# A change to a kernel

A Trainium2 kernel in Tile. Each change is traced through the code before it is run; then its result is given, and at the end why.

## The inputs

From the reference program:

~~~python
D_MODEL = 2048
BATCH = 1
SEQ = 256
DEPTH = 1
RET_HEADS = 4
RET_QK_DIM = 64
RET_V_DIM = 128
RET_WIDTH = RET_HEADS * RET_V_DIM
RET_CHUNK = 128
RET_COLS = 2 * RET_HEADS * RET_QK_DIM + 2 * RET_WIDTH
RWKV_HEADS = 8
RWKV_HEAD_DIM = 64
RWKV_WIDTH = RWKV_HEADS * RWKV_HEAD_DIM
RWKV_DECAY_RANK = 96
RWKV_A_RANK = 96
RWKV_GATE_RANK = 256
RWKV_GN_EPS = 64e-5
RWKV_COLS = 3 * RWKV_WIDTH + RWKV_DECAY_RANK + RWKV_A_RANK + RWKV_GATE_RANK
MOBA_HEADS = 8
MOBA_HEAD_DIM = 128
MOBA_WIDTH = MOBA_HEADS * MOBA_HEAD_DIM
MOBA_BLOCK = 256
MOBA_TOPK = 3
MOBA_Q_CHUNK = 32
MOBA_COLS = 3 * MOBA_WIDTH
NEG_INF = -1e30
MIX_WIDTH = RET_WIDTH + RWKV_WIDTH + MOBA_WIDTH
IN_COLS = RET_COLS + RWKV_COLS + MOBA_COLS
D_FF = 5632
CONV_WIDTH = 3
NORM_EPS = 1e-6
kernel_name = "hybrid_retention_rwkv7_moba_convffn_trunk"
_drawn_inputs = setup_inputs
def setup_inputs(seed: int = 0) -> dict:
    key = jax.random.key(seed)
    ks = jax.random.split(key, 24)
    D, L = D_MODEL, DEPTH
    f32 = jnp.float32
    def nrm(k, shape, scale):
        return jax.random.normal(k, shape, f32) * scale
    ratio = (jnp.arange(RWKV_WIDTH, dtype=f32) / (RWKV_WIDTH - 1)) ** 0.85
    return {
        "x": nrm(ks[0], (BATCH, SEQ, D), 1.0),
        "c": nrm(ks[1], (BATCH, D), 1.0),
        "w_in": nrm(ks[2], (L, D, IN_COLS), D ** -0.5),
        "w_out": nrm(ks[3], (L, MIX_WIDTH, D), MIX_WIDTH ** -0.5),
        "rwkv_mu": jax.random.uniform(ks[4], (L, RWKV_COLS), f32),
        "rwkv_w0": (-6.5 + 5.0 * ratio)[None, :] + nrm(ks[5], (L, RWKV_WIDTH), 0.1),
        "rwkv_w_up": nrm(ks[6], (L, RWKV_DECAY_RANK, RWKV_WIDTH), 0.1 * RWKV_DECAY_RANK ** -0.5),
        "rwkv_a0": nrm(ks[7], (L, RWKV_WIDTH), 0.1),
        "rwkv_a_up": nrm(ks[8], (L, RWKV_A_RANK, RWKV_WIDTH), RWKV_A_RANK ** -0.5),
        "rwkv_g_up": nrm(ks[9], (L, RWKV_GATE_RANK, RWKV_WIDTH), RWKV_GATE_RANK ** -0.5),
        "rwkv_k_k": 0.85 + nrm(ks[10], (L, RWKV_WIDTH), 0.05),
        "rwkv_k_a": 1.0 + nrm(ks[11], (L, RWKV_WIDTH), 0.05),
        "rwkv_r_k": -0.04 + nrm(ks[12], (L, RWKV_HEADS, RWKV_HEAD_DIM), 0.1),
        "rwkv_ln_w": 1.0 + nrm(ks[13], (L, RWKV_WIDTH), 0.05),
        "rwkv_ln_b": nrm(ks[14], (L, RWKV_WIDTH), 0.02),
        "w_ffn_up": nrm(ks[15], (L, D, 2 * D_FF), D ** -0.5),
        "ffn_conv_w": nrm(ks[16], (L, CONV_WIDTH, 2 * D_FF), CONV_WIDTH ** -0.5),
        "ffn_conv_b": nrm(ks[17], (L, 2 * D_FF), 0.02),
        "w_ffn_down": nrm(ks[18], (L, D_FF, D), D_FF ** -0.5),
        "w_ada": nrm(ks[19], (L, D, 6 * D), 0.5 * D ** -0.5),
        "b_ada": nrm(ks[20], (L, 6 * D), 0.02),
        "norm_mix": 1.0 + nrm(ks[21], (L, D), 0.05),
        "norm_ffn": 1.0 + nrm(ks[22], (L, D), 0.05),
        "norm_final": 1.0 + nrm(ks[23], (D,), 0.05),
    }
def setup_inputs(seed=0):
    import zlib
    import numpy as np
    out = dict(_drawn_inputs(seed))
    spreads = {}
    factors = {'rwkv_w_up': 64.0,
     'rwkv_a0': 8.0,
     'rwkv_k_k': 200.0,
     'rwkv_k_a': 8.0,
     'rwkv_ln_w': 64.0,
     'rwkv_ln_b': 200.0,
     'ffn_conv_b': 27.508,
     'norm_mix': 3.893,
     'norm_ffn': 10.114}
    for name, (base, spread) in spreads.items():
        noise = np.random.default_rng([zlib.crc32(name.encode()), seed]).standard_normal(out[name].shape)
        drawn = base * np.exp(spread * noise) if base else spread * noise
        out[name] = __import__('jax').numpy.asarray(drawn.astype(out[name].dtype))
    for name, factor in factors.items():
        out[name] = (out[name] * factor).astype(out[name].dtype)
    return out
~~~

## The kernel

This version passes the check below. Parts that the changes do not touch are left out, as marked.

~~~python
import math
import numpy as np
import concourse.bass as bass
import concourse.tile as tile
from concourse import mybir
F32 = mybir.dt.float32
F32R = mybir.dt.float32r
I32 = mybir.dt.int32
AF = mybir.ActivationFunctionType
OP = mybir.AluOpType
AX = mybir.AxisListType
T = 256
D = 2048
NF = 16
DFF = 5632
NP = DFF // 128
EPS = 1e-6
GN_EPS = 64e-5
S_TILES = [12, 13, 14, 15, 4, 5, 6, 7]
W_TILES = [0, 1, 2, 3, 8, 9, 10, 11]
R_TILES = list(range(16, 28))
M_TILES = list(range(28, 52))
VISITS = (28, 12, 14)
UP_BEGUN = (22, 8, 4)
def spread(*lists):
    keyed = [((i + 0.5) / len(a), n, x) for n, a in enumerate(lists) for i, x in enumerate(a)]
    return [x for _, _, x in sorted(keyed, key=lambda v: v[:2])]
def weight_order():
    order = {}
    def build(m, visits, nk):
        left = {}
        out = []
        for t, ks in visits:
            n = left.get(t, nk)
            left[t] = n - len(ks)
            part = (3 if left[t] == 0 else 0) if n == nk else (2 if left[t] == 0 else 1)
            out += [(t, k, k == ks[0], k == ks[-1], part) for k in ks]
        assert not any(left.values())
        order[m] = out
    out, done = [], {}
    def visit(t, upto):
        a = done.get(t, 0)
        done[t] = upto
        if upto > a:
            part = 3 if upto - a == NF else 0 if a == 0 else 2 if upto == NF else 1
            out.extend((t, k, k == a, k == upto - 1, part) for k in range(a, upto))
    for f in range(4):
        out += [(t, f, f == 0, False, 3) for t in S_TILES] + [(t, f, f == 0, f == 3, 0) for t in W_TILES]
    for t in W_TILES:
        done[t] = 4
    others = R_TILES + M_TILES
    n1, m2, m3 = VISITS
    phases = [[(t, 4) for t in spread(others[:12], others[12:n1])],
              spread([(t, 8) for t in others[n1:]], [(t, 8) for t in others[:m2]]),
              [(t, 12) for t in W_TILES + others[:m3]]]
    for g, visits in enumerate(phases):
        for i in range(4):
            f = 4 * g + 4 + i
            n = len(visits)
            for t, k in visits[n * i // 4:n * (i + 1) // 4]:
                visit(t, k)
            out += [(t, f, False, f == NF - 1, 3) for t in S_TILES]
    for t in W_TILES + others:
        visit(t, NF)
    order["in"] = out
    K = lambda a, b: list(range(4 * a, 4 * b))
    early, rest = K(0, 1) + K(2, 3), K(3, 4)
    build("out", [(t, early) for t in range(8)] + [(t, early + rest) for t in range(8, NF)]
          + [(t, rest + K(1, 2)) for t in range(8)] + [(t, K(1, 2)) for t in range(8, NF)], NF)
    pairs = []
    n = 0
    for b in UP_BEGUN:
        pairs.append(list(range(n, n + b)))
        n += b
    v = [(t, K(0, g + 1)) for g in range(3) for i in pairs[g] for t in (i, NP + i)]
    whole = list(range(n, NP))
    last = spread(*pairs) + whole
    for i in last:
        g = next((g for g in range(3) if i in pairs[g]), -1)
        v += [(t, K(g + 1, 4)) for t in (i, NP + i)]
    build("up", v, NF)
    build("down", [(t, last) for t in range(NF)], NP)
    return order, {i: n for n, i in enumerate(last)}
ORDER, RANK = weight_order()
VEC = {}
# ... lines 86 to 91 left out
NVEC = _n
CST = {}
_n = 0
for _name, _w in (("ident", 128), ("mean", 1), ("one", 1), ("sel", 2), ("d16", 2), ("par", 2), ("blk", 128),
                  ("mask", 256), ("ndist", 256)):
    CST[_name] = (_n, _w)
    _n += _w
NCST = _n
def constants():
    c = np.zeros((128, NCST), np.float64)
    p = np.arange(128)[:, None]
    i = np.arange(128)[None, :]
    def put(name, a):
        o, w = CST[name]
        c[:, o:o + w] = a
    put("ident", p == i)
    put("blk", p // 64 == i // 64)
    same = p // 32 == i // 32
    put("mask", np.concatenate([same & (p < i), same & (p <= i)], 1))
    own = np.where(p >= i, -(p - i), -1e30)
    put("ndist", np.concatenate([-(128 + p - i), own], 1))
    put("mean", 1.0 / D)
    put("one", 1.0)
    put("sel", p // 64 == np.arange(2)[None, :])
    put("d16", (p % 32) // 16 == np.arange(2)[None, :])
    put("par", p % 2 == np.arange(2)[None, :])
    dec = np.zeros((128, 4, 256))
    j = np.arange(128)[:, None]
    t = np.arange(256)[None, :]
    for h in range(4):
        lg = math.log1p(-(2.0 ** (-5 - h)))
        dec[:, h] = np.where(t >= j, np.exp(lg * np.maximum(t - j, 0)), 0.0) * 64 ** -0.5
    return c.astype(np.float32), dec.reshape(128, -1).astype(np.float32)
ADA = {"mix_shift": 0, "mix_gain": 16, "g1": 32, "ffn_shift": 48, "ffn_gain": 64, "g2": 80}
RAWB, EXTRA, CONVB, AHEAD = 3, 2, 3, 2
LATE_ADA = (16, 4, 4, 2, 0, 7, 9, 6)
EARLY = 6
WAITS = (8, 20, 24)
TASKS = 5
LEAD = ((112, 0), (145, 8), (152, 6), (164, 4), (172, 3), (186, 1))
def trunk(tc, A):
    nc = tc.nc
    V, S, PE, G = nc.vector, nc.scalar, nc.tensor, nc.gpsimd
    from contextlib import ExitStack
    ctx = ExitStack()
    def pool(name, bufs, **kw):
        return ctx.enter_context(tc.tile_pool(name=name, bufs=bufs, **kw))
    const = pool("const", 1)
    arena = pool("arena", 30)
    stream = pool("stream", 1)
    small = pool("small", 1)
    region = ctx.enter_context(ExitStack())
    extra = region.enter_context(tc.tile_pool(name="extra", bufs=EXTRA))
    mixer, tail = [], []
    def new_stage(pools, name, **kw):
        region.close()
        pools.append(region.enter_context(tc.tile_pool(name=name, reuse_waits="tile", **kw)))
    psum = pool("psum", 1, space=bass.MemoryType.PSUM)
    count = [0]
    def nm(s):
        count[0] += 1
        return f"{s}{count[0]}"
    def s4(name, dt=F32):
        return arena.tile([128, 4, T], dt, tag="s4", name=nm(name))
    def s2(name, dt=F32):
        return mixer[0].tile([128, 512], dt, tag="s2", name=nm(name), bufs=5)
    def s1(name, dt=F32):
        return mixer[0].tile([128, T], dt, tag="s1", name=nm(name), bufs=7)
    def tiny(name, w, dt=F32, bufs=4):
        return small.tile([128, w], dt, tag=f"t{w}", name=nm(name), bufs=bufs)
    alive = [0]
    def done(n=1):
        alive[0] -= n
    def bank(name="bg"):
        alive[0] += 1
        return psum.tile([128, 512], F32, tag="bg", name=nm(name), bufs=4)
    def flat(ap):
        return ap.rearrange("p a b -> p (a b)")
    def rsqrt(x, w):
        y = tiny("rsy", w)
        a = tiny("rsa", w)
        yi = y.bitcast(I32)
        V.tensor_scalar(yi, x.bitcast(I32), 1, None, op0=OP.logical_shift_right)
        V.tensor_scalar(yi, yi, -1.0, float(0x5F3759DF), op0=OP.mult, op1=OP.add)
        for _ in range(3):
            V.scalar_tensor_tensor(a, y, -0.5, y, op0=OP.mult, op1=OP.mult)
            V.tensor_tensor(a, a, x, op=OP.mult)
            V.scalar_tensor_tensor(y, a, 1.5, y, op0=OP.add, op1=OP.mult)
        return y
    cst = const.tile([128, NCST], F32, name="cst")
    vec = const.tile([128, NVEC], F32, name="vec")
    vsplit, csplit = VEC["cw0"][0], CST["blk"][0]
    S.dma_start(vec[:, 0:vsplit], A["vec"][:, 0:vsplit])
    S.dma_start(cst[:, 0:csplit], A["cst"][:, 0:csplit])
    def K(name, a=0, b=None):
        o, w = CST[name]
        return cst[:, o + a:o + (w if b is None else b)]
    def vv(name, i=0, n=1):
        o, _ = VEC[name]
        return vec[:, o + i:o + i + n]
    ident = K("ident")
    XT = [s4("x") for _ in range(4)]
    for g in range(4):
        nc.sync.dma_start(XT[g], A["xT"][:, 4 * g:4 * g + 4, :])
    def mix(a, b):
        out = []
        n = max(len(a), 1)
        j = 0
        for i, x in enumerate(a):
            out.append(x)
            want = (i + 1) * len(b) // n
            out += b[j:want]
            j = want
        return out + b[j:]
    def ada(kind, fs):
        return [("ada", p, f) for f in fs for p in ((kind,) if kind[0] == "g" else (kind + "_shift", kind + "_gain"))]
    blk = {m: [("w", m, b) for b in range(len(ORDER[m]) // 16)] for m in ORDER}
    win, out, up, down = (blk[m] for m in ("in", "out", "up", "down"))
    def begun(m, f):
        return next(n for n, o in enumerate(ORDER[m]) if o[1] >= f) // 16
    stream_items = []
    for f in range(4):
        stream_items += ada("mix", [f]) + win[f:f + 1]
    cut = [begun("in", f) for f in range(4, NF)]
    for f in range(4, NF):
        part = win[4 if f == 4 else cut[f - 5]:cut[f - 4]]
        stream_items += mix(part[:-1], ada("mix", [f])) + part[-1:]
    n_extra = len(stream_items)
    n_lead = len(stream_items) + len(win) - cut[-1] + 16
    late = ada("g1", range(NF)) + ada("ffn", range(NF))
    cut_up = [begun("up", 4 * g) for g in range(4)]
    parts = [(win[cut[-1]:], 0)] + [(out[n:n + 5], 0) for n in range(0, 20, 5)]
    parts += [(up[cut_up[g]:cut_up[g + 1]], 2) for g in range(3)]
    for n, (part, after) in zip(LATE_ADA, parts):
        n_part = len(part) - after
        stream_items += mix(part[:n_part], late[:n]) + part[n_part:]
        late = late[n:]
    cut = cut_up
    stream_items += mix(up[cut[3]:-2], ada("g2", range(4))) + up[-2:]
    stream_items += mix(down[:30], ada("g2", range(4, NF))) + down[30:]
    raws = []
    kinds = []
    chunks = []
    loaded = [0]
    consumed = [0]
    def lead():
        c = len(chunks)
        return next((n for end, n in LEAD if c < end), 0)
    def place(it):
        n = loaded[0]
        held = [kinds[i] for i in range(consumed[0], n)]
        if it[0] == "w" and n >= n_lead and held.count("arena") < lead():
            return "arena", [flat(s4("raw")) for _ in range(2)]
        if held.count("raw") + held.count("extra") < RAWB + EXTRA * (n < n_extra):
            if n < n_extra and n % 5 in (1, 3):
                return "extra", [extra.tile([128, 2048], F32, tag="raw", name=nm("raw"))]
            return "raw", [stream.tile([128, 2048], F32, tag="raw", name=nm("raw"), bufs=RAWB)]
        return None
    def pump():
        while loaded[0] < len(stream_items):
            it = stream_items[loaded[0]]
            got = place(it)
            if got is None:
                return
            kinds.append(got[0])
            raws.append(got[1])
            src = A["w_" + it[1]][it[2]] if it[0] == "w" else A["w_ada"][ADA[it[1]] + it[2]]
            w = 2048 // len(got[1])
            for i, r in enumerate(got[1]):
                nc.sync.dma_start(r, src[:, w * i:w * i + w])
            loaded[0] += 1
            if loaded[0] == 9:
                nc.sync.dma_start(cst[:, csplit:], A["cst"][:, csplit:])
                nc.sync.dma_start(vec[:, vsplit:], A["vec"][:, vsplit:])
    pump()
    silu_c = const.tile([128, 16], F32, name="silu_c")
    S.activation(silu_c, vv("c", 0, 16), AF.Silu)
    cb = const.tile([128, D], F32, name="cb")
    def ybank(name):
        return psum.tile([128, 512], F32, tag="y", name=nm(name), bufs=1)
    def mean_square(x):
        acc = None
        for g in range(4):
            sq = s4("sq")
            S.activation(sq, x[g], AF.Square)
            if acc is None:
                acc = sq
            else:
                V.tensor_tensor(acc, acc, sq, op=OP.add)
        V.tensor_tensor(acc[:, 0:2], acc[:, 0:2], acc[:, 2:4], op=OP.add)
        V.tensor_tensor(acc[:, 0], acc[:, 0], acc[:, 1], op=OP.add)
        ms = ybank("ms")
        for h in range(2):
            PE.matmul(ms[:, h:h + 1], acc[:, 0, 128 * h:128 * h + 128], K("mean"), start=(h == 0), stop=True,
                      skip_group_check=True)
        return ms
    def norm_bcast(ms, name):
        m = tiny("m", 2)
        V.tensor_scalar(m, ms[:, 0:2], EPS, None, op0=OP.add)
        r = rsqrt(m, 2)
        out = ybank(name)
        for h in range(2):
            PE.matmul(out[:, 128 * h:128 * h + 128], r[:, h:h + 1].to_broadcast([128, 128]), ident,
                      start=True, stop=True)
        return out
    XN = {"mix": XT}
    RS = {}
    def norm_scale(ms, kind):
        ps = norm_bcast(ms, "rs")
        RS[kind] = small.tile([128, T], F32, tag="rs", name="rs_" + kind)
        S.copy(RS[kind], ps[:, 0:T])
    ms = mean_square(XT)
    for g in range(4):
        ps = psum.tile([128, 512], F32, tag="bg", name=nm("cb"), bufs=4)
        for j in range(4):
            PE.matmul(ps[:, 128 * j:128 * j + 128], silu_c[:, 4 * g + j:4 * g + j + 1].to_broadcast([128, 128]), ident,
                      start=True, stop=True)
        S.copy(cb[:, 512 * g:512 * g + 512], ps)
    norm_scale(ms, "mix")
    mod = {n: const.tile([128, NF], F32, name=f"mod_{n}") for n in ADA}
    bias1 = const.tile([128, 96], F32, name="bias1")
    V.tensor_scalar(bias1, vv("b_ada", 0, 96), 1.0, None, op0=OP.add)
    H = {}
    known = {}
    def ada_block(p, f, raw):
        m = mod[p][:, f:f + 1]
        V.scalar_tensor_tensor(raw, raw, 1.0, cb, op0=OP.mult, op1=OP.mult, accum_out=m)
        if p[-4:] == "gain":
            V.scalar_tensor_tensor(m, m, bias1[:, ADA[p] + f:ADA[p] + f + 1], vv("norm_" + p[:3], f), op0=OP.add,
                                   op1=OP.mult)
            known[p[:3]] = f + 1
            if p[:3] in XN:
                h_tile(p[:3], f)
        else:
            V.tensor_tensor(m, m, vv("b_ada", ADA[p] + f), op=OP.add)
    def split(g, sl, src):
        if g not in MX:
            MX[g] = s4("mxhi", F32R), s4("mxlo", F32R)
        hi, lo = (flat(x)[:, sl] if isinstance(sl, slice) else x[:, :, sl[0]] for x in MX[g])
        S.copy(hi, src)
        V.tensor_tensor(lo, src, hi.bitcast(F32), op=OP.subtract)
    def h_tile(kind, f):
        g, j = f // 4, f % 4
        if g not in H:
            H[g] = s4("hhi", F32R), s4("hlo", F32R)
        hi, lo = H[g]
        gain, shift = (mod[kind + n][:, f:f + 1] for n in ("_gain", "_shift"))
        xn = small.tile([128, T], F32, tag="xn", name=nm("xn"), bufs=2)
        V.scalar_tensor_tensor(xn, XN[kind][g][:, j], gain, RS[kind], op0=OP.mult, op1=OP.mult)
        S.activation(hi[:, j], xn, AF.Identity, bias=shift)
        V.scalar_tensor_tensor(lo[:, j], xn, shift, hi[:, j].bitcast(F32), op0=OP.add, op1=OP.subtract)
    hooks = {}
    pos = [0]
    half_of = [0]
    def convert_until(c):
        while len(chunks) <= c and pos[0] < len(stream_items):
            it = stream_items[pos[0]]
            raw = raws[pos[0]]
            if it[0] == "ada":
                ada_block(it[1], it[2], raw[0])
            else:
                half = half_of[0]
                hi = stream.tile([128, 8, 128], F32R, tag="hi", name=nm("hi"), bufs=CONVB)
                lo = stream.tile([128, 8, 128], F32R, tag="lo", name=nm("lo"), bufs=CONVB)
                src = raw[half] if len(raw) == 2 else raw[0][:, 1024 * half:1024 * half + 1024]
                S.copy(flat(hi), src)
                V.tensor_tensor(flat(lo), src, flat(hi).bitcast(F32), op=OP.subtract)
                chunks.append((it[1], 16 * it[2] + 8 * half, hi, lo))
                half_of[0] = 1 - half
                if half_of[0]:
# ... lines 362 to 369 left out
    def group_tile(t):
        g = t // 4
        if g not in proj:
            proj[g] = s4(f"proj{g}_")
        return proj[g][:, t % 4]
    moba_tiles = {}
    def evac_in(t, part, ps):
        if t < 28:
            dst = group_tile(t)
            if ps.shape[-1] == 512:
                dst = proj[t // 4][:, t % 4:t % 4 + 2].rearrange("p a b -> p (a b)")
        else:
            if t // 4 not in moba_tiles:
                moba_tiles[t // 4] = s4("mb")
            dst = moba_tiles[t // 4][:, t % 4]
        if part in (0, 3):
            S.copy(dst, ps)
        else:
            V.tensor_tensor(dst, ps, dst, op=OP.add)
        if part == 2:
            if t == W_TILES[-1]:
                first_task[0] = (rwkv(), 0)
            if t == R_TILES[-1]:
                tasks.append((retention(), 0))
                hold.add(0)
            if t >= 28 and t % 3 == 0:
                tasks.append((moba((t - 28) // 3), 2))
    MX = {}
    finished = set()
    def retention():
# ... lines 400 to 405 left out
        ss = const.tile([128, 8], F32, name="ret_ss")
        O = s4("ret_o")
        Ov = O.rearrange("p a b -> p (a b)").rearrange("p (a b) -> p a b", a=8)
        yield 2
        for h in range(4):
            pb = slice(64 * (h % 2), 64 * (h % 2) + 64)
            q, k = q2k2[pb, h // 2], q2k2[pb, 2 + h // 2]
            sc = bank("ret_s")
            PE.matmul(sc[:, 0:256], k[:, 0:128], q, start=True, stop=True)
            PE.matmul(sc[:, 256:384], k[:, 128:256], q[:, 128:256], start=True, stop=True)
            vt = bank("ret_v")
            for j in range(2):
                PE.transpose(vt[:, 128 * j:128 * j + 128], vg[:, h, 128 * j:128 * j + 128], ident)
# ... lines 419 to 439 left out
        V.tensor_scalar(m, ss, EPS, None, op0=OP.add)
# ... lines 441 to 475 left out
        rs = tiny("rs", 2)
# ... lines 477 to 502 left out
    def rwkv():
        omu = const.tile([128, 16], F32, name="omu")
        V.tensor_scalar(omu, vv("mu", 0, 16), -1.0, 1.0, op0=OP.mult, op1=OP.add)
        oka = const.tile([128, 4], F32, name="oka")
        V.tensor_scalar(oka, vv("k_a", 0, 4), -1.0, 1.0, op0=OP.mult, op1=OP.add)
        wua = arena.tile([128, 2, 512], F32, tag="s4", name="wua")
        S.copy(wua[:, 0, 0:1], proj[3][:, 3, 0:1])
        G.dma_start(wua, A["wua"])
        gup = arena.tile([128, 2, 512], F32, tag="s4", name="gup")
        S.copy(gup[:, 0, 0:1], proj[3][:, 3, 0:1])
        G.dma_start(gup, A["g_up"])
        def shift(grp):
            x = proj[grp]
            m = s4("rwm")
            for j in range(4):
                t = 4 * grp + j
                S.activation(m[:, j], x[:, j], AF.Copy, scale=omu[:, t:t + 1])
                V.scalar_tensor_tensor(m[:, j, 1:], x[:, j, 0:T - 1], vv("mu", t), m[:, j, 1:],
                                       op0=OP.mult, op1=OP.add)
            return m
# ... lines 523 to 580 left out
        while 0 not in finished:
# ... lines 582 to 584 left out
        PC = const.tile([128, 4, 8], F32, name="pc")
        R = [arena.tile([128, 8, 128], F32, tag="s4", name=f"R{h}") for h in range(2)]
        vT, bT, kT = (arena.tile([128, 2, 512], F32, tag="s4", name=n) for n in ("vT", "bT", "kT"))
# ... lines 588 to 645 left out
        X = {}
        YV = arena.tile([128, 2, 512], F32, tag="s4", name="yv")
# ... lines 648 to 699 left out
        for n in (2, 4, 8):
            for m, b in enumerate(range(0, 16, 2 * n)):
                lo, up = slice(b, b + n), slice(b + n, b + 2 * n)
                tv = tmp[:, n ** 3 * m:n ** 3 * (m + 1)].rearrange("p (c j k) -> p c j k", c=n, j=n)
                pv = pr[:, n * n * m:n * n * (m + 1)].rearrange("p (c j) -> p c j", c=n)
                V.tensor_tensor(tv, adv[:, None, up, lo].to_broadcast([128, n, n, n]),
                                xv[:, lo, None, lo].to_broadcast([128, n, n, n]), op=OP.mult)
                V.tensor_reduce(pv, tv, axis=AX.X, op=OP.add)
            for m, b in enumerate(range(0, 16, 2 * n)):
                lo, up = slice(b, b + n), slice(b + n, b + 2 * n)
                tv = tmp[:, n ** 3 * m:n ** 3 * (m + 1)].rearrange("p (c i j) -> p c i j", c=n, i=n)
                pv = pr[:, n * n * m:n * n * (m + 1)].rearrange("p (c j) -> p c j", c=n)
                V.tensor_tensor(tv, xv[:, up, up].rearrange("p j i -> p i j")[:, None].to_broadcast([128, n, n, n]),
                                pv[:, :, None, :].to_broadcast([128, n, n, n]), op=OP.mult)
                V.tensor_reduce(xv[:, lo, up], tv, axis=AX.X, op=OP.add)
            yield
# ... lines 716 to 722 left out
        bd = [arena.tile([128, 8, 128], F32, tag="s4", name=f"bd{h}") for h in range(2)]
# ... lines 724 to 733 left out
        for h in range(2):
            for g in range(2):
                y = bank("y")
                for e in range(4):
                    hd = 4 * g + e
                    PE.matmul(y[:, 128 * e:128 * e + 128], bd[h][:, hd], R[h][:, hd], start=(e == 0), stop=True,
                              skip_group_check=True)
                yield
                y1 = s2("y1")
                S.activation(y1, y, AF.Copy, scale=K("d16", 0, 1))
                yield 1
                zp = bank("zp")
                for e in range(4):
                    PE.matmul(zp[:, 128 * e:128 * e + 128], X[h, g][:, e, 0:128], y1[:, 128 * e:128 * e + 128],
# ... lines 748 to 753 left out
                for e in range(4):
                    hd = 4 * g + e
                    PE.matmul(y[:, 128 * e:128 * e + 128], bd[h][:, hd], z1[:, 128 * e:128 * e + 128], start=False,
                              stop=True, skip_group_check=True)
                yield
                S.copy(R[h][:, 4 * g:4 * g + 4], y.rearrange("p (a b) -> p a b", a=4))
                done()
                yield 1
            mt = bank("mt")
            for f in range(4):
                m = s1("m1c")[:, 0:128]
# ... lines 765 to 770 left out
        U = arena.tile([128, 2, 512], F32, tag="s4", name="U")
        sb = mixer[0].tile([128, 4, 128], F32, name="sb")
        pcs = mixer[0].tile([128, 4, 128], F32, name="pcs")
        V.memset(sb, 0.0)
        mixed = s4("mix_rwkv")
        for h in range(2):
            y = psum.tile([128, 512], F32, tag="y", name=f"yps{h}", bufs=1)
            for hd in range(8):
                cs = slice(64 * hd, 64 * hd + 64)
                PE.matmul(y[:, cs], ident, YV[:, h, cs], start=(hd == 0), stop=False, skip_group_check=True)
            yield 2
            for q in range(4):
# ... lines 783 to 787 left out
                if c > 0:
                    ups = bank("u")
                    for f in range(4):
                        PE.matmul(ups[pb, 128 * f:128 * f + 128], M1[:, f, ts], sb[:, f], start=True, stop=True)
                    for f in range(4):
                        PE.matmul(y[pb, 128 * f:128 * f + 128], Rt[:, f, ts], sb[:, f], start=False, stop=False,
                                  skip_group_check=True)
                if c < 7:
                    sp = bank("sp")
                    for f in range(4):
                        fs = slice(128 * f, 128 * f + 128)
                        PE.matmul(sp[:, fs], kT[pb, h, fs], vT[pb, h, fs], start=(f == 0), stop=False,
                                  skip_group_check=True)
                if c > 0:
                    V.tensor_tensor(uu, ups[pb].rearrange("p (a b) -> p a b", a=8), u0, op=OP.add)
                    done()
                    if c < 7:
                        for f in range(4):
                            S.activation(pcs[:, f], sb[:, f], AF.Copy, scale=PC[:, f, c:c + 1])
                else:
                    V.tensor_copy(uu, u0)
                yield
                if c < 7:
                    for f in range(4):
                        fs = slice(128 * f, 128 * f + 128)
                        PE.matmul(sp[:, fs], bT[pb, h, fs], U[pb, h, fs], start=False, stop=True,
                                  skip_group_check=True)
                    spv = sp.rearrange("p (a b) -> p a b", a=4)
                    for e in range(2):
                        eb = slice(64 * e, 64 * e + 64)
                        es = slice(64 * e, 64 * e + 64)
                        if c > 0:
                            V.tensor_tensor(sb[eb, :, es], spv[eb, :, es], pcs[eb, :, es], op=OP.add)
                        else:
                            V.tensor_copy(sb[eb, :, es], spv[eb, :, es])
                    done()
                yield 2 * (q < 3)
            for hd in range(8):
                PE.matmul(y[:, 64 * hd:64 * hd + 64], X[h, hd // 4][:, hd % 4, 128:256],
                          U[:, h, 64 * hd:64 * hd + 64], start=False, stop=True, skip_group_check=True)
            yield
            y8 = y.rearrange("p (a b) -> p a b", a=8)
            mean = tiny("mean", 8)
            V.tensor_reduce(mean, y8, axis=AX.X, op=OP.add)
            V.tensor_scalar(mean, mean, -1.0 / 64, None, op0=OP.mult)
            yc = s2("yc")
            yc8 = yc.rearrange("p (a b) -> p a b", a=8)
            V.tensor_tensor(yc8, y8, mean[:, :, None].to_broadcast([128, 8, 64]), op=OP.add)
            sq = s2("sq")
            S.activation(sq, yc, AF.Square, scale=0.125)
            yield
            var = tiny("var", 8)
            V.tensor_reduce(var, sq.rearrange("p (a b) -> p a b", a=8), axis=AX.X, op=OP.add)
            V.tensor_scalar(var, var, GN_EPS, None, op0=OP.add)
            rstd = rsqrt(var, 8)
            V.tensor_tensor(yc8, yc8, rstd[:, :, None].to_broadcast([128, 8, 64]), op=OP.mult)
            yield 1
            yt = bank("yt")
            for f in range(4):
                PE.transpose(yt[:, 128 * f:128 * f + 128], yc[:, 128 * f:128 * f + 128], ident)
            yield
            sl = slice(128 * h, 128 * h + 128)
            for f in range(4):
                dst = mixed[:, f, sl]
                V.scalar_tensor_tensor(dst, yt[:, 128 * f:128 * f + 128], vv("ln_w", f), bv[:, f, sl],
                                       op0=OP.mult, op1=OP.add)
                V.scalar_tensor_tensor(dst, dst, vv("ln_b", f), gate[:, f, sl], op0=OP.add, op1=OP.mult)
            done()
            split(1, (sl,), mixed[:, :, sl])
            yield
        finished.add(1)
    x1 = []
    def step(t):
        try:
            need = next(t)
            return (t, need or 0)
        except StopIteration:
            return None
    def run_tasks(n):
        for i in range(n):
            head = first_task[0]
            if head and alive[0] + head[1] <= 3 and (i % 2 == 0 and not hold - finished or not tasks):
                first_task[0] = step(head[0])
                continue
            for i, (t, need) in enumerate(tasks):
                if alive[0] + need <= 3:
                    break
            else:
                if head and alive[0] + head[1] <= 3:
                    first_task[0] = step(head[0])
                continue
            tasks.pop(i)
            again = step(t)
            if again:
                tasks.append(again)
    def run_until(ready):
        while not ready():
            run_tasks(1)
    def out_start():
        for g in range(4):
            x = s4("x1")
            S.copy(x[:, 0, 0:1], mod["g1"][:, NF - 1:])
            G.dma_start(x, A["xT"][:, 4 * g:4 * g + 4, :])
            x1.append(x)
        for g in (0, 2):
            run_until(lambda: g in finished)
    def wait_for(g):
        run_until(lambda: g in finished)
    def evac_out(t, part, ps):
        dst = x1[t // 4][:, t % 4]
        V.scalar_tensor_tensor(dst, ps, mod["g1"][:, t:t + 1], dst, op0=OP.mult, op1=OP.add)
        if part == 2:
            if t:
                norm_sum()
            norm_acc(t, dst)
    norm = {}
    def norm_acc(t, x):
        sq = small.tile([128, T], F32, tag="xn", name=nm("nsq"), bufs=2)
        S.activation(sq, x, AF.Square)
        norm.setdefault("sq", []).append(sq)
    def norm_sum(last=False):
        while len(norm["sq"]) > (not last):
            t = norm["n"] = norm.get("n", -1) + 1
            if t == 0:
                norm["ps"] = psum.tile([128, 512], F32, tag="y", name=nm("nps"), bufs=1)
            sq = norm["sq"].pop(0)
            for h in range(2):
                PE.matmul(norm["ps"][:, h:h + 1], sq[:, 128 * h:128 * h + 128], K("mean"), start=(t + h == 0),
                          stop=(t == NF - 1), skip_group_check=True)
    XG = []
    c0 = const.tile([128, 2 * EARLY], F32, name="c0")
    def ffn_early():
        new_stage(tail, "tail", bufs=4)
        hi, lo = (tail[0].tile([128, 4, T + 2], F32R, tag="gt", name=n) for n in ("xghi", "xglo"))
        XG.extend((hi, lo))
        gain, shift = mod["ffn_gain"], mod["ffn_shift"]
        for f in range(4):
            S.activation(hi[:, f, 0:T], x1[0][:, f], AF.Copy, scale=gain[:, f:f + 1])
            V.scalar_tensor_tensor(lo[:, f, 0:T], x1[0][:, f], gain[:, f:f + 1], hi[:, f, 0:T].bitcast(F32),
                                   op0=OP.mult, op1=OP.subtract)
        sh = shift[:, 0:4, None].to_broadcast([128, 4, 2])
        S.copy(hi[:, :, T:], sh)
        V.tensor_tensor(lo[:, :, T:], sh, hi[:, :, T:].bitcast(F32), op=OP.subtract)
    def ffn_start():
        norm_sum(True)
        norm_scale(norm["ps"], "ffn")
        XN["ffn"] = x1
        H.clear()
        for f in range(known["ffn"]):
            hooks.setdefault(first_up + H_LAG + f // 2, []).append(lambda f=f: h_tile("ffn", f))
    def scale_early():
        for i in range(EARLY // 2):
            V.tensor_tensor(UP[i], UP[i], RS["ffn"][:, None, :].to_broadcast([128, 4, T]), op=OP.mult)
    GT = {}
    uv = {}
    UP = {}
    def evac_up(t, part, ps):
        i = t % NP
        if part == 0:
            if i // 2 not in UP:
                UP[i // 2] = s4("up")
            S.copy(UP[i // 2][:, 2 * (i % 2) + t // NP], ps[:, 0:T])
            if i < EARLY:
                S.copy(c0[:, 2 * i + t // NP:2 * i + t // NP + 1], ps[:, T:T + 1])
                if i == EARLY - 1 and t >= NP:
                    scale_early()
            return
        if part < 3:
            sb = UP[i // 2][:, 2 * (i % 2) + t // NP]
            if i < EARLY:
                j = 2 * i + t // NP
                V.scalar_tensor_tensor(sb, ps, c0[:, j:j + 1], sb, op0=OP.add, op1=OP.add)
            else:
                V.tensor_tensor(sb, ps, sb, op=OP.add)
            ps = sb
        u = tail[0].tile([128, T], F32, tag="u", name=nm("u"), bufs=5)
        S.activation(u, ps, AF.Identity, scale=vv("cw2", t), bias=vv("cb", t))
        V.scalar_tensor_tensor(u[:, 1:], ps[:, 0:T - 1], vv("cw1", t), u[:, 1:], op0=OP.mult, op1=OP.add)
        V.scalar_tensor_tensor(u[:, 2:], ps[:, 0:T - 2], vv("cw0", t), u[:, 2:], op0=OP.mult, op1=OP.add)
        if t < NP:
            uv[t] = u
            return
        S.activation(u, u, AF.Silu)
        v = uv.pop(i)
        V.tensor_tensor(v, v, u, op=OP.mult)
        g, j = RANK[i] // 4, RANK[i] % 4
        if g not in GT:
            first = lambda n: tail[0].tile([128, 4, T], F32R, tag="gt", name=nm(n))
            GT[g] = (first("ghi"), first("glo")) if g < 2 else (s4("ghi", F32R), s4("glo", F32R))
        hi, lo = GT[g]
        S.copy(hi[:, j], v)
        V.tensor_tensor(lo[:, j], v, hi[:, j].bitcast(F32), op=OP.subtract)
    def evac_down(t, part, ps):
        dst = x1[t // 4][:, t % 4]
        V.scalar_tensor_tensor(dst, ps, mod["g2"][:, t:t + 1], dst, op0=OP.mult, op1=OP.add)
        if t == 0:
            norm["acc"] = small.tile([128, T], F32, tag="rs", name="final_sq")
            S.activation(norm["acc"], dst, AF.Square)
        else:
            sq = small.tile([128, T], F32, tag="xn", name=nm("nsq"), bufs=2)
            S.activation(sq, dst, AF.Square)
            V.tensor_tensor(norm["acc"], norm["acc"], sq, op=OP.add)
        S.activation(dst, dst, AF.Copy, scale=vv("norm_final", t))
    def finish():
        ps = bank("ms")
        for h in range(2):
            PE.matmul(ps[:, h:h + 1], norm["acc"][:, 128 * h:128 * h + 128], K("mean"), start=(h == 0), stop=True,
                      skip_group_check=True)
        rs = norm_bcast(ps, "rs3")
        for g in range(4):
            V.tensor_tensor(x1[g], x1[g], rs[:, None, 0:T].to_broadcast([128, 4, T]), op=OP.mult)
            nc.sync.dma_start(A["outT"][:, 4 * g:4 * g + 4, :], x1[g])
    def operands(m, k):
        src = H if m in ("in", "up") else MX if m == "out" else GT
        if m == "down":
            k = RANK[k]
        hi, lo = src[k // 4]
        return hi[:, k % 4], lo[:, k % 4]
    evac = {"in": evac_in, "out": evac_out, "up": evac_up, "down": evac_down}
    n_chunks = sum(len(w) for w in ORDER.values()) // 8
    H_LAG = 2
    first_mix = next(n for n, o in enumerate(ORDER["in"]) if o[4] == 2) // 8 + 1
    first_out = len(ORDER["in"]) // 8
    first_up = first_out + len(ORDER["out"]) // 8
    first_down = first_up + len(ORDER["up"]) // 8
    hooks.setdefault(first_mix, []).append(lambda: new_stage(mixer, "mixer", bufs=1))
    hooks.setdefault(first_out, []).append(out_start)
    hooks.setdefault(first_out + WAITS[0], []).append(lambda: wait_for(3))
    hooks.setdefault(first_out + WAITS[1], []).append(lambda: wait_for(1))
    hooks.setdefault(first_out + WAITS[2], []).append(ffn_early)
    hooks.setdefault(first_up, []).append(ffn_start)
    opened, both, pair, turn = {}, {}, [None], [0]
    for c in range(n_chunks):
        convert_until(c + AHEAD)
        for f in hooks.pop(c, []):
            f()
        m, base, whi, wlo = chunks[c]
        ready = []
        for j in range(8):
            t, k, first, last, part = ORDER[m][base + j]
            if first:
                spare = c >= first_up
                turn[0] += 1
                if m == "in" and k == 0 and t in S_TILES + W_TILES:
                    if t % 2 == 0:
                        tag, n = ("bg", 4) if t in S_TILES else ("mm", 3) if t != W_TILES[-2] else ("y", 1)
                        pair[0] = psum.tile([128, 512], F32, tag=tag, name=nm("pair"), bufs=n)
                    both[t] = pair[0]
                    opened[t] = pair[0][:, T * (t % 2):T * (t % 2) + T]
                elif spare and turn[0] % 2:
                    opened[t] = psum.tile([128, 512], F32, tag="bg", name=nm("mm"), bufs=4)
                else:
                    opened[t] = psum.tile([128, 512], F32, tag="mm", name=nm("mm"), bufs=3)
            early = m == "up" and t % NP < EARLY and k < 4
            ps = opened[t][:, 0:T + 2] if early else opened[t][:, 0:T]
            hi, lo = (x[:, k] for x in XG) if early else operands(m, k)
            two = t in both
            PE.matmul(ps, whi[:, j], hi, start=first and not (two and t % 2), stop=False, skip_group_check=two)
            PE.matmul(ps, whi[:, j], lo, start=False, stop=False, skip_group_check=two)
            PE.matmul(ps, wlo[:, j], hi, start=False, stop=last, skip_group_check=two)
            if last:
                del opened[t]
                if not two:
                    ready.append((t, part, ps))
                elif t % 2:
                    ready.append((t - 1, part, both.pop(t)))
                    del both[t - 1]
        for t, part, ps in ready:
            evac[m](t, part, ps)
        run_tasks(TASKS)
    finish()
    ctx.close()
_INS = ["vec", "cst", "dec", "xT", "w_ada", "w_in", "w_out", "w_up", "w_down", "wua", "g_up"]
def layouts(inputs):
    f = {k: np.asarray(v) for k, v in inputs.items()}
    fm = lambda a: np.ascontiguousarray(a.reshape(-1, 128).T)
    a = {}
    a["xT"] = np.ascontiguousarray(f["x"][0].T.reshape(NF, 128, T).transpose(1, 0, 2))
    mu = np.zeros((16, 128), np.float32)
    m0 = f["rwkv_mu"][0]
# ... lines 1068 to 1089 left out
    def cut(w, order, kt):
        n = w.shape[1] // 128
        t = w.reshape(kt, 128, n, 128)
        ks = np.array([o[1] for o in order])
        ts = np.array([o[0] for o in order])
        blocks = t[ks, :, ts, :].reshape(-1, 16, 128, 128)
        return np.ascontiguousarray(blocks.transpose(0, 2, 1, 3)).reshape(-1, 128, 2048)
# ... lines 1097 to 1104 left out
    p[:, 3584:] = q
    a["w_in"] = cut(p, ORDER["in"], NF)
    a["w_out"] = cut(f["w_out"][0], ORDER["out"], NF)
    a["w_up"] = cut(f["w_ffn_up"][0], ORDER["up"], NF)
    a["w_down"] = cut(f["w_ffn_down"][0], ORDER["down"], NP)
    return a
def kernel(**inputs):
    import concourse.bacc as bacc
    from concourse.bass_utils import run_bass_kernel_spmd
    nc = bacc.Bacc("TRN2", target_bir_lowering=False, num_devices=1)
    arrays = layouts(inputs)
    A = {n: nc.dram_tensor(n, arrays[n].shape, F32, kind="ExternalInput").ap() for n in _INS}
    A["outT"] = nc.dram_tensor("outT", (128, NF, T), F32, kind="ExternalOutput").ap()
    with tile.TileContext(nc) as tc:
        trunk(tc, A)
    r = run_bass_kernel_spmd(nc, [arrays], core_ids=[0])
    o = np.asarray(r.results[0]["outT"])
    return np.ascontiguousarray(o.transpose(2, 1, 0)).reshape(1, T, D)
~~~

## The check

Each version is built for the chip and then run in the instruction-level simulator with its race detector on. The run must end, and the outputs must be finite and agree with the reference within bounds. A version can fail by a data race, a semaphore race, a deadlock, NaN or inf, wrong values, a read of memory that it has not written, or a refusal by the build. The simulator fills memory that was never written with NaN and refuses most reads of bytes that still belong to an earlier tile. Tile gives a tile its slot at its first write; tiles of one tag take their slots in the order in which the code first writes them, while other ready work may be reordered; a deadlock over slots is found when the kernel is built.

## Change 1, to the kernel above

~~~diff
--- before.py
+++ after.py
@@ -20,7 +20,7 @@
 W_TILES = [0, 1, 2, 3, 8, 9, 10, 11]
 R_TILES = list(range(16, 28))
 M_TILES = list(range(28, 52))
-VISITS = (28, 12, 14)
+VISITS = (30, 20, 17)
 UP_BEGUN = (22, 8, 4)
 def spread(*lists):
     keyed = [((i + 0.5) / len(a), n, x) for n, a in enumerate(lists) for i, x in enumerate(a)]
@@ -124,11 +124,11 @@
     return c.astype(np.float32), dec.reshape(128, -1).astype(np.float32)
 ADA = {"mix_shift": 0, "mix_gain": 16, "g1": 32, "ffn_shift": 48, "ffn_gain": 64, "g2": 80}
 RAWB, EXTRA, CONVB, AHEAD = 3, 2, 3, 2
-LATE_ADA = (16, 4, 4, 2, 0, 7, 9, 6)
-EARLY = 6
-WAITS = (8, 20, 24)
+LATE_ADA = (18, 2, 4, 2, 0, 7, 7, 8)
+EARLY = 8
+WAITS = (7, 20, 28)
 TASKS = 5
-LEAD = ((112, 0), (145, 8), (152, 6), (164, 4), (172, 3), (186, 1))
+LEAD = ((116, 0), (145, 8), (152, 6), (164, 4), (172, 3), (186, 1))
 def trunk(tc, A):
     nc = tc.nc
     V, S, PE, G = nc.vector, nc.scalar, nc.tensor, nc.gpsimd
@@ -215,7 +215,7 @@
     cut = [begun("in", f) for f in range(4, NF)]
     for f in range(4, NF):
         part = win[4 if f == 4 else cut[f - 5]:cut[f - 4]]
-        stream_items += mix(part[:-1], ada("mix", [f])) + part[-1:]
+        stream_items += part + ada("mix", [f]) if f == 4 else mix(part[:-1], ada("mix", [f])) + part[-1:]
     n_extra = len(stream_items)
     n_lead = len(stream_items) + len(win) - cut[-1] + 16
     late = ada("g1", range(NF)) + ada("ffn", range(NF))
@@ -897,23 +897,21 @@
         dst = x1[t // 4][:, t % 4]
         V.scalar_tensor_tensor(dst, ps, mod["g1"][:, t:t + 1], dst, op0=OP.mult, op1=OP.add)
         if part == 2:
-            if t:
-                norm_sum()
             norm_acc(t, dst)
     norm = {}
     def norm_acc(t, x):
-        sq = small.tile([128, T], F32, tag="xn", name=nm("nsq"), bufs=2)
-        S.activation(sq, x, AF.Square)
-        norm.setdefault("sq", []).append(sq)
-    def norm_sum(last=False):
-        while len(norm["sq"]) > (not last):
-            t = norm["n"] = norm.get("n", -1) + 1
-            if t == 0:
-                norm["ps"] = psum.tile([128, 512], F32, tag="y", name=nm("nps"), bufs=1)
-            sq = norm["sq"].pop(0)
-            for h in range(2):
-                PE.matmul(norm["ps"][:, h:h + 1], sq[:, 128 * h:128 * h + 128], K("mean"), start=(t + h == 0),
-                          stop=(t == NF - 1), skip_group_check=True)
+        if t == 0:
+            norm["acc"] = small.tile([128, T], F32, tag="rs", name=nm("acc"))
+            S.activation(norm["acc"], x, AF.Square)
+        else:
+            sq = small.tile([128, T], F32, tag="xn", name=nm("nsq"), bufs=2)
+            S.activation(sq, x, AF.Square)
+            (V if t == NF - 1 else G).tensor_tensor(norm["acc"], norm["acc"], sq, op=OP.add)
+    def norm_mean(ps):
+        for h in range(2):
+            PE.matmul(ps[:, h:h + 1], norm["acc"][:, 128 * h:128 * h + 128], K("mean"), start=(h == 0), stop=True,
+                      skip_group_check=True)
+        return ps
     XG = []
     c0 = const.tile([128, 2 * EARLY], F32, name="c0")
     def ffn_early():
@@ -929,8 +927,7 @@
         S.copy(hi[:, :, T:], sh)
         V.tensor_tensor(lo[:, :, T:], sh, hi[:, :, T:].bitcast(F32), op=OP.subtract)
     def ffn_start():
-        norm_sum(True)
-        norm_scale(norm["ps"], "ffn")
+        norm_scale(norm_mean(ybank("nps")), "ffn")
         XN["ffn"] = x1
         H.clear()
         for f in range(known["ffn"]):
@@ -980,23 +977,14 @@
     def evac_down(t, part, ps):
         dst = x1[t // 4][:, t % 4]
         V.scalar_tensor_tensor(dst, ps, mod["g2"][:, t:t + 1], dst, op0=OP.mult, op1=OP.add)
-        if t == 0:
-            norm["acc"] = small.tile([128, T], F32, tag="rs", name="final_sq")
-            S.activation(norm["acc"], dst, AF.Square)
-        else:
-            sq = small.tile([128, T], F32, tag="xn", name=nm("nsq"), bufs=2)
-            S.activation(sq, dst, AF.Square)
-            V.tensor_tensor(norm["acc"], norm["acc"], sq, op=OP.add)
+        norm_acc(t, dst)
         S.activation(dst, dst, AF.Copy, scale=vv("norm_final", t))
     def finish():
-        ps = bank("ms")
-        for h in range(2):
-            PE.matmul(ps[:, h:h + 1], norm["acc"][:, 128 * h:128 * h + 128], K("mean"), start=(h == 0), stop=True,
-                      skip_group_check=True)
-        rs = norm_bcast(ps, "rs3")
-        for g in range(4):
-            V.tensor_tensor(x1[g], x1[g], rs[:, None, 0:T].to_broadcast([128, 4, T]), op=OP.mult)
-            nc.sync.dma_start(A["outT"][:, 4 * g:4 * g + 4, :], x1[g])
+        rs = norm_bcast(norm_mean(bank("ms")), "rs3")
+        for a, b in ((0, 1), (1, 4), (4, 8), (8, 12), (12, 16)):
+            x = x1[a // 4][:, a % 4:(b - 1) % 4 + 1]
+            V.tensor_tensor(x, x, rs[:, None, 0:T].to_broadcast([128, b - a, T]), op=OP.mult)
+            nc.sync.dma_start(A["outT"][:, a:b, :], x)
     def operands(m, k):
         src = H if m in ("in", "up") else MX if m == "out" else GT
         if m == "down":
~~~

### Trace

**Step 1. Hunks in order.**
- `VISITS = (30, 20, 17)`: reorders the `in` weight entries, so `ORDER["in"]`, `cut`, `first_mix` and the host layout change.
- `LATE_ADA`, `EARLY = 8`, `WAITS = (7, 20, 28)`, `LEAD` 116: placement of ada items, width of `c0`, trips of `scale_early`, hook chunks, and when `arena` raws may start.
- The `f == 4` stream line: both mix-4 ada items move behind their part.
- `norm_acc`: accumulates squares in SBUF tag `rs`, with adds on GpSimd. `norm_sum` is removed and `norm_mean` added.
- `ffn_start`: `norm_mean(ybank("nps"))`, PSUM tag `y`.
- `evac_down` shares `norm_acc`; `finish` stores in five pieces.

**Step 2. The `in` order.** Is every tile covered once per k?
- Phase 0 visits 30 of `others` to 4. Phase 1 visits `others[30:]` to 8 (k 0..7) and `others[:20]` to 8. Phase 2 takes `W_TILES` 4→12 and `others[:17]` 8→12.
- The final loop does W 4 each (32), 17×4 = 68, 3×8 = 24, 10×12 = 120 and 6×8 = 48: 292 entries.
- `visit` emits `range(a, upto)` and returns nothing when `upto == a`, so each tile has 16 entries. The total is 52×16 = 832, 104 chunks, and `first_out` stays 104.
- `part` is 0 for a = 0, 2 at NF and 1 between, so `evac_in` copies first and adds after.
- The host uses the same `ORDER` in `cut(p, ORDER["in"], NF)`.

**Step 3. Is `H` written before use?**
- In phase g the visits use k < 4g+4, while `f = 4g+4+i` comes first from the S entries, so `begun("in", f)` finds that entry's block.
- For f = 4 the items are `win[4:cut[0]]`, then the shift and gain. Block `cut[0]` is the first holding k ≥ 4.
- `convert_until` walks `pos` in order, so `ada_block`, and through it `h_tile("mix", 4)`, precedes the conversion of that block and its matmuls.
- For f = 5..15 the form is unchanged; ada items precede the part's last block.

**Step 4. Raw slots and the stage change.**
- Up to five consecutive items are held; n%5 in (1,3) gives two `extra` and three `raw`, matching `EXTRA` and `RAWB` in any window.
- The first `part == 2` entry lies just past entry 540, chunk 67, so `first_mix` is 68, after all f = 15 entries. Stream items before `n_extra` are consumed by then, so closing `extra` is safe.

**Step 5. `LATE_ADA`.**
- The sum is 18+2+4+2+0+7+7+8 = 48, equal to 16 g1 + 32 ffn.
- All g1 items and ffn f0 fall in the `in` tail; `out_start` at chunk 104 reads `mod["g1"][:, NF - 1:]` after `convert_until(106)`, so it is written.
- `out` blocks 0–4 bring f1, 5–9 bring f2 and f3, 10–14 bring f4. `ffn_early` at chunk 132 reads gain and shift 0..3, written by about chunk 124.
- The first `up` part gives 7 items: f5, f6, f7, shift 8. K(1,2) needs f ≤ 7: met. The next 7 give gain 8 through f11: met. The next 8 give f12..15: met. The two trailing blocks (`after` = 2) keep the ada items ahead of each cut.
- `n_lead` still adds 16, against 18 items. It only gates `"w"` items, and `lead()` is 0 before 116 converted chunks, so nothing starts early.

**Step 6. `WAITS`.**
- `out` entries: 8 tiles × 8 = 64 (chunks 0–7), then 8 × 12 = 96 (to chunk 19), then 8 × 8 = 64 (chunks 20–27), then 8 × 4.
- MX group 3 is first used at entry 72, chunk 9; its wait at 7 is early enough. Group 1 is first used inside chunk 20, where the hook runs before the matmuls.
- `ffn_early` at 28 reads `x1[0]`, whose tiles 0..3 are complete by chunk 23. `XG` is first read at chunk 32.
- By then groups 0, 2, 3 and 1 have been waited for, so `mixer` is closed after its users.

**Step 7. `EARLY = 8`.**
- 16 tiles × 4 k = 64 entries, `up` chunks 0–7. `H[0]` is first read at chunk 8; the hooks for f = 0..3 run at +2 and +3.
- `c0` is [128, 16], with top index 2·7+1 = 15. `scale_early` runs at i = 7, t ≥ NP, right after the copy into `UP[3]`, and covers `UP[0..3]`, i = 0..7.
- `RS["ffn"]` exists since chunk 136. The output is 258 fp32 columns, within one bank. `c0` grows by 16 bytes.
- `XG` holds two of four `gt` slots; `GT[1]` needs them only after completions that start long after chunk 7 of `up`.

**Step 8. Tag `rs`, one slot.** Could `RS["ffn"]` wait for an `acc` that waits for it?
- The sequence is `RS["mix"]` (last read in `h_tile("mix", 15)`), then `acc` from `evac_out` at t = 0, then `norm_mean`'s matmuls reading `acc`, `norm_bcast`, and only then the copy into `RS["ffn"]`.
- `RS["ffn"]` is last read by `h_tile` and `scale_early` within `up`; the second `acc` starts in `down` at t = 0. Each holder ends before the next one's first write, without a cycle.
- `norm["acc"]` is rebound at t = 0. Part-2 visits in `out`, and visits in `down`, go t = 0..15.

**Step 9. The GpSimd adds.**
- `acc` and `sq` are fp32 SBUF [128, 256], so the PSUM ban in the Trainium skill's GPSIMD page does not touch them.
- That page warns that consecutive Pool instructions are no barrier between cores; these adds are elementwise on the same partitions, and Tile also orders the accesses. The t = 15 add on VectorE depends on the t = 14 result and is semaphored.
- `xn` has two slots; each `sq` is released by its add, which depends on nothing later.

**Step 10. PSUM in `norm_mean`.**
- h = 0 has `start`, clearing the bank's bits; h = 1 without it writes column 1, whose bit is clear, and so overwrites, as the skill's PSUM page describes.
- `nps` in tag `y` is read by the `tensor_scalar` before `norm_bcast` writes its own `y` bank. `yps1` ended before the wait on group 1.

**Step 11. `finish`.**
- Slices: (0,1) → `[:, 0:1]`, (1,4) → `[:, 1:4]`, (4,8) → `[:, 0:4]`, likewise the last two. Widths equal b − a and all 16 columns are stored.
- One PSUM operand per VectorE instruction.

**Step 12. Arena slots.**
- At the peak of `in`, apart from the tiles of the tasks: XT 4, H 8, proj 7 groups, mb 6 groups: 25 of 30. Both versions have all groups begun by phase 1.
- The final part shrinks from 40 to 36.5 chunks, so fewer task steps precede the release of `H`, and arena raws start later (116). Both loosen pressure.
- At `up` chunk 6: 16 raw slots + x1 4 + H 4 + UP 3 = 27.
- Parts of `retention`, `rwkv` and all of `moba` are left out, so the exact interleaving of their slots cannot be formed.

**Step 13. Weighing.** No printed line yields a fault. The riskiest new access is the reuse of the single `rs` slot by `acc`, closed by `norm_scale` evaluating `norm_bcast` before it writes `RS[kind]`. The residual doubt is a slot cycle in the arena through the moved task steps. The forecast is a pass.

Verdict before the run: it passes the check (chance of passing: 85 in 100).

### Result

The version passed the check.

## Why change 1 passed

A near version produced NaN or inf:

~~~text
NonfiniteError: rsy2008_15128 has 3 nan elements, 1.171875%
~~~

From that version to this one:

~~~diff
--- before.py
+++ after.py
@@ -907,5 +907,5 @@
             sq = small.tile([128, T], F32, tag="xn", name=nm("nsq"), bufs=2)
             S.activation(sq, x, AF.Square)
-            G.tensor_tensor(norm["acc"], norm["acc"], sq, op=OP.add)
+            (V if t == NF - 1 else G).tensor_tensor(norm["acc"], norm["acc"], sq, op=OP.add)
     def norm_mean(ps):
         for h in range(2):
@@ -982,5 +982,4 @@
     def finish():
         rs = norm_bcast(norm_mean(bank("ms")), "rs3")
-        rs = norm_bcast(ps, "rs3")
         for a, b in ((0, 1), (1, 4), (4, 8), (8, 12), (12, 16)):
             x = x1[a // 4][:, a % 4:(b - 1) % 4 + 1]
~~~

The easiest place to break is the argument that `finish` hands to `norm_bcast`. The passing version keeps one call, `rs = norm_bcast(norm_mean(bank("ms")), "rs3")`, and `norm_mean` returns the bank into whose first two columns it has just put the mean squares.

The near version kept `rs = norm_bcast(ps, "rs3")` after it. In the kernel before change 1 that line was safe, because `ps = bank("ms")` made `ps` local to `finish`. With that assignment gone, Python's scope rule, visible in the code, takes `ps` from `trunk`. Its last binding there is `for t, part, ps in ready:`, the product of the last `down` tile. So no name error arises, and the second `rs` is built from signed values.

`rsqrt` seeds itself by shifting the bits of its input. For an input between about -0.93 and -0.23 the seed `0x5F3759DF` minus the shifted bits falls just below zero, a NaN pattern. The message fits: `rsy` is [128, 2], and 3 of 256 elements is 1.171875%. The message does not name the call, but every other call of `rsqrt` also stands in the version that passed. The move of the last add to `V` cannot make a NaN.

On a chip. No chip run of this version is shown, and a pass in the simulator leaves that open.

The trace in hindsight. The forecast was right. Step 10 decided the norm itself: the mean lands in a bank that is cleared and read in order. Step 11 covered the stores, but no step asked which `ps` the new `finish` could see. Step 4 is false as worded: "chunk 68, after all f = 15 entries". Only the S entries of f = 15 end at entry 539; the W tiles and `others` reach k = 15 in the final 292 entries, from 543 on. The stage change holds all the same, since the `extra` items end with the block before `begun("in", 15)`. Step 12 is false in part. `XT` 4 and `H` 8 are not held together, since `XT[0]` is last read for f = 3 and `H[3]` is first written for f = 12, so 25 is only an upper bound for these four kinds of tile. Nor are all groups begun in the arena by phase 1: `proj[3]` and `proj[1]` are first written when the S tiles are evacuated, at the end of phase 2. The evacuation in `up` chunk 6 (i = 6) writes `UP[3]`, so `UP` then holds 4 slots and that sum is 28, still within 30. The counts of entries and chunks hold on recount. The pass settles the open doubt over arena slots in step 12, which rested on left-out lines.

To carry over. When a function is folded into a helper and a local assignment goes, check every later use of that name in nested Python functions: an outer variable of the same name can take its place silently, with legal shapes and wrong data.
